# A change to a kernel

A Trainium2 kernel in raw Bass. Each change is traced through the code before it is run; then its result is given, and at the end why.

## The inputs

From the reference program:

~~~python
D_MODEL = 2048
BATCH = 1
SEQ = 512
DEPTH = 1
CHUNK = 64
D_MIX = D_MODEL
N_ATTN_HEADS = 16
HEAD_DIM = 64
D_ATTN = N_ATTN_HEADS * HEAD_DIM
D_RNN = D_MIX - D_ATTN
N_RNN_BLOCKS = 16
RNN_BLOCK = D_RNN // N_RNN_BLOCKS
RNN_CONV_W = 4
RG_C = 8.0
D_FF = 3 * D_MODEL
FFN_CONV_W = 3
Q_BLOCK = 128
EPS = 1e-6
D_IN = 3 * D_ATTN + N_ATTN_HEADS + 2 * D_RNN
SPLITS = (D_ATTN, 2 * D_ATTN, 3 * D_ATTN, 3 * D_ATTN + N_ATTN_HEADS, 3 * D_ATTN + N_ATTN_HEADS + D_RNN)
kernel_name = "fox_rglru_hymba_sandwich_block"
_drawn_inputs = setup_inputs
def setup_inputs(seed: int = 0) -> dict:
    key = jax.random.key(seed)
    ks = jax.random.split(key, 24)
    f32 = jnp.float32
    nrm = lambda k, shape, s: jax.random.normal(k, shape, f32) * s
    gain = lambda k, shape: 1.0 + 0.02 * jax.random.normal(k, shape, f32)
    L = DEPTH
    u = jax.random.uniform(ks[10], (L, D_RNN), f32, 0.9, 0.999)
    a0 = u ** (1.0 / RG_C)
    rg_lambda = jnp.log(a0) - jnp.log1p(-a0)
    return {
        "x": jax.random.normal(ks[0], (BATCH, SEQ, D_MODEL), f32),
        "norm_mix_pre": gain(ks[1], (L, D_MODEL)),
        "w_in": nrm(ks[2], (L, D_MODEL, D_IN), D_MODEL ** -0.5),
        "b_forget": 2.0 + 0.5 * jax.random.normal(ks[3], (L, N_ATTN_HEADS), f32),
        "conv_rnn_w": nrm(ks[4], (L, RNN_CONV_W, D_RNN), RNN_CONV_W ** -0.5),
        "conv_rnn_b": nrm(ks[5], (L, D_RNN), 0.01),
        "w_rg_a": nrm(ks[6], (L, N_RNN_BLOCKS, RNN_BLOCK, RNN_BLOCK), RNN_BLOCK ** -0.5),
        "b_rg_a": nrm(ks[7], (L, D_RNN), 0.01),
        "w_rg_x": nrm(ks[8], (L, N_RNN_BLOCKS, RNN_BLOCK, RNN_BLOCK), RNN_BLOCK ** -0.5),
        "b_rg_x": nrm(ks[9], (L, D_RNN), 0.01),
        "rg_lambda": rg_lambda,
        "norm_attn_out": gain(ks[11], (L, D_ATTN)),
        "norm_rnn_out": gain(ks[12], (L, D_RNN)),
        "w_out": nrm(ks[13], (L, D_MIX, D_MODEL), D_MIX ** -0.5),
        "norm_mix_post": gain(ks[14], (L, D_MODEL)),
        "norm_ffn_pre": gain(ks[15], (L, D_MODEL)),
        "w_gate": nrm(ks[16], (L, D_MODEL, D_FF), D_MODEL ** -0.5),
        "w_up": nrm(ks[17], (L, D_MODEL, D_FF), D_MODEL ** -0.5),
        "conv_ffn_w": nrm(ks[18], (L, FFN_CONV_W, D_FF), FFN_CONV_W ** -0.5),
        "conv_ffn_b": nrm(ks[19], (L, D_FF), 0.01),
        "w_down": nrm(ks[20], (L, D_FF, D_MODEL), D_FF ** -0.5),
        "norm_ffn_post": gain(ks[21], (L, D_MODEL)),
    }
def setup_inputs(seed=0):
    import zlib
    import numpy as np
    out = dict(_drawn_inputs(seed))
    spreads = {}
    factors = {'b_rg_a': 26.838,
     'b_rg_x': 8.0,
     'norm_attn_out': 16.333,
     'norm_rnn_out': 17.232,
     'norm_mix_post': 3.389,
     'norm_ffn_pre': 3.309,
     'conv_ffn_b': 22.862,
     'norm_ffn_post': 16.402}
    for name, (base, spread) in spreads.items():
        noise = np.random.default_rng([zlib.crc32(name.encode()), seed]).standard_normal(out[name].shape)
        drawn = base * np.exp(spread * noise) if base else spread * noise
        out[name] = __import__('jax').numpy.asarray(drawn.astype(out[name].dtype))
    for name, factor in factors.items():
        out[name] = (out[name] * factor).astype(out[name].dtype)
    return out
~~~

## The kernel

This version passes the check below. Parts that the changes do not touch are left out, as marked.

~~~python
from contextlib import ExitStack
import concourse.bass as bass
from concourse import mybir
F32 = mybir.dt.float32
F32R = mybir.dt.float32r
ALU = mybir.AluOpType
ACT = mybir.ActivationFunctionType
AXX = mybir.AxisListType.X
P = 128
S = 512
D = 2048
KT = D // P
# ... lines 13 to 18 left out
QT = S // P
UK = 8
UW = UK * P
# ... lines 22 to 25 left out
U_MIX = 2
U_OUT = U_MIX + PER_PAIR * NP
U_FF = U_OUT + 2 * KT
# ... lines 29 to 31 left out
U_FAST = U_FF + 4 * PLAIN
U_HID = U_FAST + 7 * NS
HS = S // 2
GROUPS = 4
PER_GROUP = FT // 2
NU = U_DOWN + GROUPS * PER_GROUP
N_OUT, N_FF, N_FAST, N_HID = U_OUT - U_MIX, U_FF - U_MIX, U_FAST - U_MIX, U_HID - U_MIX
CH = 3
CK = UK
PAIRS_OUT = KT // 2
ND = CH * PAIRS_OUT
# ... lines 43 to 51 stand in the diff
           ((0, 2), (1, 7), (2, 8), (5, 11), (3, 13), (4, 15), (6, 17)))
SQUARES_BY_ROUND = (0, 0, 0, 2, 5, 8, 10, 12, 14)
# ... lines 54 to 63 left out
MORE = (32, 64)
# ... lines 65 to 86 left out
AFTER_Y = 2 * KT
OPEN = 8
EARLY = 2
X1_STEPS = tuple((k, h) for h in range(2) for k in range(3)) + tuple((k, 2) for k in range(3, KT))
T_ORDER = (0, 1, 4, 5, 6, 7, 2, 3)
LINE = 64
LOG1P = [1.0 / n for n in (15, 13, 11, 9, 7, 5, 3)]
def word(t):
    return t.bitcast(F32)
def at_least(eng, sem, value):
    if isinstance(value, int) and value <= 0:
        return
    eng.wait_ge(sem, value)
# ... lines 100 to 112 left out
def block_kernel(nc, xT, par_d, weights, gate_w, out):
# ... lines 114 to 117 left out
    with ExitStack() as ctx:
        def sb_in(stack, name, shape, dt=F32):
            return stack.enter_context(nc.sbuf_tensor(name, [P, *shape], dt))
        def sb(name, shape, dt=F32):
            return sb_in(ctx, name, shape, dt)
        def sem(name):
            return ctx.enter_context(nc.semaphore(name))
# ... lines 125 to 127 left out
        cols = sb("cols", [2, QT])
        sb("four_cols", [QT])
        raw = sb("raw", [2, UW])
        ones = sb("ones", [P])
        rms = sb("rms", [S])
        sq = sb("sq", [2, S])
        std = sq[:, 1]
        acc = sb("acc", [S])
        ident = sb("ident", [P])
        even_odd = w_all[:, 0:4 * UW + 4 * LINE // 4].rearrange("p (b x) -> p b x", b=2)
        w_hi, w_lo = [[even_odd[:, :, S * c:S * c + S].rearrange("p b (a n) -> p a b n", n=P) for c in (2 + part, part)]
                      for part in range(2)]
        banks = [ctx.enter_context(nc.psum_tensor(f"bank{i}", [P, S], F32)) for i in range(8)]
        PJ, SB, PT = banks[0:2], banks[2:5], banks[5:8]
# ... lines 142 to 148 stand in the diff
        plain.close()
        act_hi = sb("act_hi", [KT, S], F32R)
# ... lines 151 to 195 left out
        start.close()
# ... lines 197 to 203 stand in the diff
        rms_b = sb_in(outp, "rms_b", [S])
        o1 = sb_in(outp, "o1", [S])
        o2 = sb_in(outp, "o2", [S])
        outp.close()
# ... lines 208 to 217 left out
        raw_s24 = sb_in(ffn, "raw_s24", [UW])
        pv = sb_in(ffn, "pv", [HS])
# ... lines 220 to 230 left out
        pu = sb_in(ffn, "pu", [HS])
        ffn.close()
        names = """par_landed hi_done split_done unit_used consts_set zeros_set
# ... lines 234 to 240 left out
            res_landed og_scaled x1_done x1_stored x1sq_done x1sum_ready
            gate_taken tap_done conv_done gelu_done h_done x1_gained t_formed t_hi_done t_split
            a11_landed a12_landed a22_landed s3_half s3_landed s2_done s4_done
            p1_copied pu_done pw_done c22_done c11_taken c12_done c21_done
            diag_done spread_done
# ... lines 246 to 252 stand in the diff
         wf_landed, wf_hi_done, wf_split, f_done, f_low_done, f_taken, f_ready, f_exp,
# ... lines 254 to 264 left out
         p1_copied, pu_done, pw_done, c22_done, c11_taken, c12_done, c21_done,
         diag_done, spread_done,
# ... lines 267 to 273 stand in the diff
        raw_landed = [sem(f"raw_landed{s}") for s in range(2)]
# ... lines 275 to 290 left out
        def col(name, i=0):
            c = COLS[name] + i
            return par[:, c:c + 1] if isinstance(c, int) else par[:, bass.ds(c, 1)]
        def tile_of(t, i, part=slice(0, P)):
# ... lines 295 to 301 left out
        def k_tiles(t):
            return t.rearrange("p (a b n) -> p a b n", b=2, n=P)
        def early(m, part):
            return k_tiles(w_early[:, m, part])
        def x1_cols(h):
            return slice(0, S) if h == 2 else slice(HS * h, HS * h + HS)
# ... lines 308 to 316 left out
        P00, P01, P10, P11 = [act_quadrant(r, n) for r in range(2) for n in range(2)]
        T0, T1, T2, T3 = [t_slot(t) for t in range(4)]
# ... lines 319 to 326 left out
            return last + 7 if c == CH - 1 and n == 6 else last + n
# ... lines 328 to 337 stand in the diff
            c, o = (i - NS) // PAIRS_OUT, (i - NS) % PAIRS_OUT
            u, n = U_DOWN + o // 2 * PER_GROUP + CK * c, o % 2 * 2 * P + r * P
            return weights[u:u + CK].rearrange("u p (t n) -> t p u n", t=2)[kh][:, :, n:n + P]
        def q_place(m):
            return (p1[:], pu[:]) if m < 2 else (sq[:, 0, 0:HS], sq[:, 0, HS:S])
# ... lines 343 to 348 left out
        def _(sp):
# ... lines 350 to 353 left out
            def opening_unit(m):
# ... lines 355 to 357 left out
                four = raw[:, m % 2].rearrange("p (i n) -> p i n", i=4)
# ... lines 359 to 383 left out
            with sp.Fori(1, NP) as p:
                for i, w in enumerate(PAIR_ORDER):
                    sp.wait_ge(split_done, p * PER_PAIR + (i - 1))
                    sp.dma_start(raw[:, i % 2], weights[bass.ds(p * PER_PAIR + (U_MIX + w), 1)].rearrange(
                        "a p n -> p (a n)")).then_inc(raw_landed[i % 2], 16)
            for c, parts in enumerate(OUT_PARTS):
                sp.wait_ge(split_done, N_OUT + c - 1)
                two = raw[:, c % 2].rearrange("p (t n) -> p t n", t=2)
                for half, k0, k1, at in parts:
                    src = weights[U_OUT:U_OUT + 4].rearrange("(t h) p n -> h p t n", h=2)[half]
                    sp.dma_start(two[:, :, P * at:P * (at + k1 - k0)], src[:, :, P * k0:P * k1]).then_inc(
                        raw_landed[c % 2], 16)
            def whole_units(t0, t1):
                with sp.Fori(t0, t1) as t:
                    for s in range(2):
# ... lines 399 to 417 stand in the diff
                    sp.wait_ge(split_done, splits(i, n))
# ... lines 419 to 422 left out
            for i in range(NF):
# ... lines 424 to 430 left out
                if i < NS:
                    sp.dma_start(raw_s1[:, i % 2], weights[u + 2]).then_inc(s1_half[i % 2], 16)
# ... lines 433 to 454 left out
                else:
                    sp.wait_ge(split_done, N_FAST)
                if i < NS:
                    sp.dma_start(raw[:, 1], weights[u + 1]).then_inc(a12_landed, 16)
                else:
                    sp.dma_start(in_k(raw[:, 1]), down_weights(i, 0, 1)).then_inc(a12_landed, 16)
# ... lines 461 to 464 left out
                if i < NS:
                    sp.dma_start(raw_a22[:], weights[u + 3]).then_inc(a22_landed, 16)
                else:
                    sp.dma_start(in_k(raw_a22[:]), down_weights(i, 1, 1)).then_inc(a22_landed, 16)
            for t in range(KT):
# ... lines 470 to 483 stand in the diff
            def load_gates(p):
# ... lines 485 to 489 left out
            pool.memset(ones[:], 1.0).then_inc(consts_set, 1)
            pool.memset(ident[:], 0.0).then_inc(zeros_set, 1)
            pool.memset(mask[:], 0.0).then_inc(zeros_set, 1)
            pool.memset(xr[:, 0:4], 0.0).then_inc(zeros_set, 1)
            pool.memset(acc[:], 0.0).then_inc(zeros_set, 1)
# ... lines 495 to 602 left out
            for i in range(NF):
# ... lines 604 to 626 left out
                    add_to_s1(i + 2)
# ... lines 628 to 636 stand in the diff
                act.wait_ge(raw_landed[s], (u - s) * 8 + (16 + more[s]))
                at_least(act, unit_used, u - 1)
                act.activation(w_hi[s], k_tiles(raw[:, s]), ACT.Copy).then_inc(hi_done, 1)
            def root(n, bank, dst, width=D):
                act.wait_ge(sum_done, n)
                act.activation(dst, bank[:], ACT.Sqrt, scale=1.0 / width, bias=eps[:, 0:1]).then_inc(std_done, 1)
            def pt_his(n, e):
                for b, (c, w) in enumerate(T_BANKS):
                    act.wait_ge(pt_done, n * 3 + (b + 1))
                    act.activation(pt_hi[e][:, c:c + w], HEAD_BANKS[e][b][:, 0:w], ACT.Copy).then_inc(pt_hi_done, 1)
# ... lines 647 to 838 left out
            act.wait_ge(raw_landed[0], (N_OUT + 6) * 8 + 16 + MORE[0])
            act.wait_ge(unit_used, N_OUT + 4)
            act.activation(w_hi[0], k_tiles(raw[:, 0]), ACT.Copy).then_inc(hi_done, 1)
            root(2, PT[1], rms_a[:], DA)
            root(3, PT[2], rms_b[:], DA)
            def out_square(t):
                act.wait_ge(o_done, t + 1)
                act.activation(sq[:, 0], o1[:], ACT.Square).then_inc(osq_done, 1)
            split(N_OUT + 7, 1)
            split(N_OUT + 8, 0)
            out_square(0)
            out_square(1)
            split(N_OUT + 9, 1)
            out_square(2)
# ... lines 853 to 879 stand in the diff
                act.activation(sq[:, 0, x1_cols(h)], o1[:, x1_cols(h)], ACT.Square).then_inc(osq_done, 1)
            def half_root(h, sums):
                q = slice(2 * h, 2 * h + 2)
                act.wait_ge(sum_done, 4 + h)
                act.activation(cols[:, 0, q], sums[:, 0:2], ACT.Sqrt, scale=1.0 / D, bias=eps[:, 0:1]).then_inc(std_done, 1)
# ... lines 885 to 891 stand in the diff
                act.wait_ge(x1_done, step + 1)
                act.activation(act_hi[:, k, c], x1[:, k, c], ACT.Copy, scale=col("g_ffn", k)).then_inc(act_hi_done, 1)
            def x1_whole(k):
                act.activation(og[:, k], x1[:, k], ACT.Square).then_inc(x1sq_done, 1)
                act.dma_start(out[:, k], x1[:, k]).then_inc(x1_stored, 16)
            last_square(0)
            half_root(0, SB[2])
            x1_hi(0)
            x1_hi(1)
# ... lines 901 to 907 stand in the diff
                x1_whole(k)
# ... lines 909 to 918 left out
            def gain_x1(i):
                k = T_ORDER[i]
                act.wait_ge(act_split, AFTER_Y + k + KT // 2 + 4)
# ... lines 922 to 1016 left out
            for i in range(NF):
# ... lines 1018 to 1040 left out
                if NS <= i < NS + 2 * PAIRS_OUT:
# ... lines 1042 to 1050 left out
                    act.activation(Y_STAGE[n % 2][0][:, 0:HS], banks[2 + 3 * (i % 2)][:, 0:HS], ACT.Copy).then_inc(
                        c11_taken, 1)
                hi(i + 1, 0)
                hi(i + 1, 1)
# ... lines 1055 to 1069 stand in the diff
            def split(u, s):
                dve.wait_ge(hi_done, u + 1)
                dve.tensor_tensor(w_lo[s], k_tiles(raw[:, s]), word(w_hi[s]), ALU.subtract).then_inc(split_done, 1)
            def lo_of_scaled(k, src, gain, n):
                dve.wait_ge(act_hi_done, n + 1)
                dve.scalar_tensor_tensor(out=tile_of(act_lo, k), in0=tile_of(src, k), scalar=col(gain, k),
                                         in1=word(tile_of(act_hi, k)), op0=ALU.mult,
                                         op1=ALU.subtract).then_inc(act_split, 1)
            def invert_root(n, dst, src, inverted):
                dve.wait_ge(std_done, n)
                dve.reciprocal(dst, src).then_inc(rms_set, 1)
                dve.wait_ge(rms_set, inverted)
            def invert_half(h):
                q, shape = slice(2 * h, 2 * h + 2), [P, QT // 2, P]
# ... lines 1084 to 1137 left out
            def logits(n, e, p, i0, i1):
# ... lines 1139 to 1145 left out
                for i, (qt, b, bc, c) in list(enumerate(S_SEGS))[i0:i1]:
# ... lines 1147 to 1155 left out
                    diag = sm[:, c + w - P:c + w]
# ... lines 1157 to 1404 left out
            def out_tile(t, s, after_taken=None):
                first, second = OUT_BANKS[s]
                if isinstance(t, int) and t == 0:
                    dve.wait_ge(unit_used, N_OUT + 5)
                else:
                    dve.wait_ge(unit_used, t * 2 + (N_OUT + 2))
                chain(dve.tensor_tensor(o1[:], first[:], rms_a[:], ALU.mult))
                dve.tensor_tensor(o2[:], second[:], rms_b[:], ALU.mult).then_inc(wo_taken, 1)
                if after_taken:
                    after_taken()
                dve.wait_ge(wo_taken, t + 1)
                dve.tensor_tensor(o1[:], o1[:], o2[:], ALU.add).then_inc(o_done, 1)
                dve.wait_ge(o_done, t + 1)
                dve.tensor_scalar(tile_of(og, t), o1[:], col("g_post", t), None, ALU.mult)
                dve.wait_ge(osq_done, t + 1)
                ins = dve.tensor_tensor(acc[:], acc[:], sq[:, 0], ALU.add)
                if isinstance(t, int) and t == KT - 2:
                    ins.then_inc(osum_ready, 1)
                    dve.wait_ge(osum_ready, 1)
                else:
                    chain(ins)
# ... lines 1426 to 1447 left out
            with dve.Fori(1, 3) as i:
                chain.loop(i - 1, 8)
                for m in range(4):
                    split(i * 8 + (N_OUT + 2 * m + 3), 1)
                    out_tile(i * 4 + m, m)
# ... lines 1453 to 1477 stand in the diff
                dve.wait_ge(og_scaled, step + 1)
                dve.tensor_tensor(x1[:, k, c], x1[:, k, c], og[:, k, c], ALU.add).then_inc(x1_done, 1)
            def x1_lo(step):
                k, h = X1_STEPS[step]
                c = x1_cols(h)
                dve.wait_ge(act_hi_done, 2 * KT + step + 1)
                dve.scalar_tensor_tensor(out=act_lo[:, k, c], in0=x1[:, k, c], scalar=col("g_ffn", k),
                                         in1=word(act_hi[:, k, c]), op0=ALU.mult, op1=ALU.subtract).then_inc(act_split, 1)
            dve.wait_ge(last_h0_made, 1)
# ... lines 1487 to 1493 left out
            dve.wait_ge(spread_done, 1)
# ... lines 1495 to 1503 left out
            x1_lo(2)
            invert_half(1)
            dve.wait_ge(spread_done, 2)
            scale_og(3)
            add_x1(3)
            scale_og(4)
            add_x1(4)
            x1_lo(3)
# ... lines 1512 to 1525 stand in the diff
                dve.wait_ge(unit_used, used)
                at_least(dve, conv_done, j)
# ... lines 1528 to 1698 left out
            def first_of_b(i):
# ... lines 1700 to 1707 left out
                ya, yb = y_pair(i)
# ... lines 1709 to 1766 left out
            for i in range(NF):
# ... lines 1768 to 1797 left out
                    add_y_square(k)
# ... lines 1799 to 1831 stand in the diff
                (ah, al), (bh, bl) = a, b
                pe.matmul(dst, ah, bh, start=start, stop=False, skip_group_check=goes_on)
                pe.matmul(dst, ah, bl, start=False, stop=False, skip_group_check=goes_on)
                return pe.matmul(dst, al, bh, start=False, stop=stop, skip_group_check=goes_on)
# ... lines 1836 to 1874 left out
            def spread(bank, n, c):
                pe.wait_ge(diag_done, n)
                pe.matmul(bank[:, c], ones[:], sq[:, 0, c], start=True, stop=True).then_inc(spread_done, 1)
            def score_parts(e, qt, b, bc):
                h = slice(HD * e, HD * e + HD)
                q, keys = slice(P * qt, P * qt + P), slice(0, P * (qt + 1))
                dst = HEAD_BANKS[e][b][:, bc:bc + P * (qt + 1)]
                return ((dst, q_hi[h, q], k_hi[h, keys]), (dst, q_hi[h, q], k_lo[h, keys]),
                        (dst, q_lo[h, q], k_hi[h, keys]))
            def scores(heads):
                for i, (qt, b, bc, _) in enumerate(S_SEGS):
                    last = {}
                    for t in range(3):
                        for e in heads:
                            dst, q, k = score_parts(e, qt, b, bc)[t]
# ... lines 1890 to 1893 left out
            def transposes(n, e):
                pe.wait_ge(probs_ready, n + 1)
                at_least(pe, pt_split, n * 3)
                for i, (j, b, bc, _) in enumerate(T_SEGS):
                    for qt in range(j, QT):
                        c = S_COL[qt] + P * j
                        dst = HEAD_BANKS[e][b][:, bc + P * (qt - j):bc + P * (qt - j) + P]
# ... lines 1901 to 2028 left out
            def out_half(t, s, half, middle=None):
                u = t * 2 + (N_OUT + half)
                unit_by_tokens(u, half, half, OUT_BANKS[s][half], True, True, middle)
# ... lines 2032 to 2073 left out
            with pe.Fori(1, KT // 4 - 1) as i:
                for m in range(4):
                    pe.wait_ge(wo_taken, i * 4 + (m - 3))
                    out_half(i * 4 + m, m, 0)
# ... lines 2078 to 2089 stand in the diff
                    ins = pe.matmul(bank[:, j:j + 1], src[:, HS * h + P * j:HS * h + P * j + P], ones[:, 0:1],
                                    start=first and j == 0, stop=last, skip_group_check=True)
                return ins
            def last_quarter(h, half, within=None):
# ... lines 2094 to 2100 left out
            def right_in_first(i):
# ... lines 2102 to 2105 left out
                if i == 6:
                    pe.wait_ge(osq_done, KT)
                    out_sums(0, sq[:, 0], False, True).then_inc(sum_done, 1)
# ... lines 2109 to 2112 left out
            last_quarter(0, 1).then_inc(last_h0_made, 1)
            pe.wait_ge(wo_taken, KT)
            last_quarter(1, 0, right_in_first).then_inc(unit_used, 1)
            last_quarter(1, 1, spread_in_second).then_inc(unit_used, 1)
# ... lines 2117 to 2123 stand in the diff
                    w = (early(m, 0)[:, c // 2, c % 2], early(m, 1)[:, c // 2, c % 2]) if m < EARLY else w_tile(m % 2, c)
                    if h == 2:
# ... lines 2126 to 2131 left out
            out_sums(1, acc, True, False)
            pe.wait_ge(osq_done, KT + 1)
            out_sums(1, sq[:, 0], False, True).then_inc(sum_done, 1)
# ... lines 2135 to 2141 stand in the diff
            x1_step(5)
            for k in range(3, KT):
# ... lines 2144 to 2151 left out
            tile(N_FF + 12, PT[2])
            pe.wait_ge(std_done, 6)
            tile(N_FF + 14, SB[2])
            pe.wait_ge(gate_taken, 3)
# ... lines 2156 to 2161 stand in the diff
                pe.wait_ge(split_done, splits(i, n))
                if i >= NS:
                    pe.wait_ge(tn_split, t_splits((i - NS) // PAIRS_OUT, n))
# ... lines 2165 to 2170 stand in the diff
            def unsplit_product(i, n, region, start):
                w, summed = k_tiles(RAW_OF[n](i)), operand(i, n)[3]
# ... lines 2173 to 2176 left out
                else:
                    landed, each = {0: (a11_landed, 16), 1: (s2_done, 1), 4: (a12_landed, 16), 6: (a22_landed, 16)}[n]
                    pe.wait_ge(landed, each * (i + 1))
                pe.wait_ge(t_landed[n], 16 * ((i - NS) // PAIRS_OUT) + 16)
                for k in range(UK):
                    last = pe.matmul(region, w[:, k // 2, k % 2], summed[:, k], start=start and k == 0, stop=k == UK - 1,
                                     skip_group_check=not start)
# ... lines 2184 to 2189 left out
            for i in range(NF):
# ... lines 2191 to 2201 left out
                if i > 1:
                    pe.wait_ge(c12_done, i - 1)
# ... lines 2204 to 2210 left out
                pe.wait_ge(p1_copied, i + 1)
                one_product(i, 4, a, False)
# ... lines 2213 to 2244 stand in the diff
    import numpy as np
    import concourse.bacc as bacc
# ... lines 2247 to 2259 left out
    weights = np.zeros((NU, P, UW), np.float32)
# ... lines 2261 to 2288 left out
~~~

## The check

Each version is built for the chip and then run in the instruction-level simulator with its race detector on. The run must end, and the outputs must be finite and agree with the reference within bounds. A version can fail by a data race, a semaphore race, a deadlock, NaN or inf, wrong values, a read of memory that it has not written, or a refusal by the build. The simulator fills memory that was never written with NaN and refuses most reads of bytes that still belong to an earlier tile. The race detector takes semaphore waits and drains, with what follows from them, as order. Queue order serves between TensorE's matmuls and transposes, except in the row-tile case below; on another engine it does not order a compute instruction's write after an earlier compute instruction's read, whatever the distance. It also counts as data races, when nothing orders them, two engines on one PSUM bank and 32-partition quadrant, reads included; two matmuls from different row tiles of one tiling mode into one bank and quadrant; and two Pool instructions in which different Q7 cores both read or both write the same 16 partitions, the cores being counted from each operand's start partition. A wait on an engine's compute instruction covers its earlier compute instructions. Most reads of SBUF or PSUM bytes last written under another tensor's name are refused, padding included.

## Change 1, to the kernel above

~~~diff
--- before.py
+++ after.py
@@ -43,9 +43,10 @@
 NF = NS + ND
 HT = FT // 2
 T_PLACE = {0: 0, 2: 1, 4: 2, 5: 3, 3: 4, 1: 5, 6: 6}
-ADD_BY_DVE = (15,)
-ADD_BY_PE = (1, 3, 5, 8, 10, 13)
-ADD_BY_POOL = (0, 2, 4, 6, 7, 9, 11, 12, 14)
+END_PARTS = tuple((t, 1) for t in range(6)) + tuple((t, 2) for t in range(6, KT)) + tuple((t, 0) for t in range(6))
+ADD_BY_DVE = (20, 21)
+ADD_BY_PE = (1, 3, 5, 7, 9, 11, 13, 16, 18)
+ADD_BY_POOL = (0, 2, 4, 6, 8, 10, 12, 14, 15, 17, 19)
 UNSPLIT = {NS: (1, 2, 3, 4, 6), NS + 1: (6,), NS + PAIRS_OUT: (3, 4, 6), NS + 2 * PAIRS_OUT: (3, 4, 6)}
 T_TURNS = (((0, -9), (5, 10), (1, 12), (2, 13), (3, 14), (4, 15), (6, 23)),
            ((0, 2), (1, 7), (2, 8), (5, 11), (3, 13), (4, 15), (6, 17)),
@@ -142,7 +143,7 @@
         HEAD_BANKS = (SB, PT)
         OUT_BANKS = ((SB[0], SB[1]), (SB[2], PJ[1]), (PJ[0], PT[0]), (PT[1], PT[2]))
         LAST_BANKS = ((PT[1], PT[2]), (SB[0], PT[2]))
-        ROOT_BANKS = (PJ[1], SB[2], PT[2])
+        ROOT_BANKS = (PJ[1], SB[2])
         plain = ExitStack()
         act_hi_f32 = sb_in(plain, "act_hi_f32", [KT, S])
         act_lo_f32 = sb_in(plain, "act_lo_f32", [KT, S])
@@ -197,7 +198,8 @@
         outp = ExitStack()
         sb_in(outp, "pad_of_w_early", [LINE // 4])
         w_early = sb_in(outp, "w_early", [EARLY, 2, UW], F32R)
-        sb_in(outp, "rest_of_y_t_place", [KT * S - LINE // 4 - EARLY * 2 * UW])
+        raw_early = sb_in(outp, "raw_early", [EARLY, UW])
+        sb_in(outp, "rest_of_y_t_place", [KT * S - LINE // 4 - EARLY * 3 * UW])
         og = sb_in(outp, "og", [KT, S])
         x1 = sb_in(outp, "x1", [KT, S])
         rms_a = sb_in(outp, "rms_a", [S])
@@ -246,7 +248,7 @@
             s_copied s_added te_ready tq_ready t3_ready te_stored to_stored tq_stored t3_stored
             th_done tn_split ysq2_done yacc_added root_done
             z_done x1_back taken_d taken_p taken_a pe_added
-            last_h0_made
+            last_h0_made root_kept
             stored dve_chain""".split()
         (par_landed, hi_done, split_done, unit_used, consts_set, zeros_set,
          act_hi_done, act_split, sq_done, sq_added, sums_cleared, sum_done, std_done, rms_set,
@@ -267,7 +269,7 @@
          s_copied, s_added, te_ready, tq_ready, t3_ready, te_stored, to_stored, tq_stored, t3_stored,
          th_done, tn_split, ysq2_done, yacc_added, root_done,
          z_done, x1_back, taken_d, taken_p, taken_a, pe_added,
-         last_h0_made,
+         last_h0_made, root_kept,
          stored, dve_chain) = [sem(n) for n in names]
         first_landed, first_hi_done, first_split = [sem(n) for n in ("first_landed", "first_hi_done", "first_split")]
         x_landed = [sem(f"x_landed{c}") for c in range(len(X_CHUNKS))]
@@ -328,10 +330,26 @@
         t2_flat = tsum_f32[:, 2].rearrange("p a k n -> p (a k n)")
         Y_TILES = [gb[:, 0:S], cv[:], up[:], sq[:, 0]] + [t2_flat[:, S * t:S * t + S] for t in range(8)] + [
             h_out[:, 0], h_out[:, 1], y_rest[:], rms[:]]
-        ADD_BANKS = (banks[5], banks[6], banks[7], banks[2], banks[4], banks[3])
+        ADD_BANKS = (banks[6], banks[7], banks[2], banks[4], banks[3])
+        END_SUMS, END_ROOTS = (banks[0], banks[5]), (banks[1], banks[0])
         Y_STAGE = ((rms[:], y_rest[:]), (h_out[:, 0], h_out[:, 1]))
         def x1_place(t):
             return (P11, T3)[t // 8][2 + t // 4 % 2][:, t % 4 * 2:t % 4 * 2 + 2]
+        def x1_half(t, h):
+            return (P11, T3)[t // 8][2 + t // 4 % 2][:, t % 4 * 2 + h]
+        def x1_pair_half(t, h):
+            return (P11, T3)[t // 8][2 + t // 4 % 2][:, t % 4 * 2 + h:t % 4 * 2 + h + 3:2]
+        def end_cols(h):
+            return slice(0, S) if h == 2 else slice(HS * h, HS * h + HS)
+        def end_x1(part):
+            t, h = END_PARTS[part]
+            return x1_place(t) if h == 2 else x1_half(t, h)
+        def end_y(part):
+            t, h = END_PARTS[part]
+            return in_two(Y_TILES[t]) if h == 2 else Y_TILES[t][:, end_cols(h)]
+        def end_bank(n):
+            bank = ADD_BANKS[n % len(ADD_BANKS)]
+            return in_two(bank[:]) if END_PARTS[ADD_BY_PE[n]][1] == 2 else bank[:, 0:HS]
         def in_two(t):
             return t.rearrange("p (a n) -> p a n", n=HS)
         def down_weights(i, r, kh):
@@ -399,19 +417,21 @@
                         sp.wait_ge(split_done, t * 2 + (s - 1))
                         sp.dma_start(raw[:, s], weights[bass.ds(t * 2 + (U_MIX + s), 1)].rearrange(
                             "a p n -> p (a n)")).then_inc(raw_landed[s], 16)
-            def opening_units(m, place):
-                s, half, c = m % 2, m // 4, m % 4 * 2 * P
+            def opening_units(m, dst, landed, parts=1):
+                half, c = m // 4, m % 4 * 2 * P
                 four = weights[U_FF:U_FF + OPEN].rearrange("(i h) p n -> h p i n", h=2)[half][:, :, c:c + 2 * P]
-                sp.wait_ge(split_done, place - 1)
-                sp.dma_start(raw[:, s].rearrange("p (i n) -> p i n", i=4), four).then_inc(raw_landed[s], 16)
-            whole_units((N_OUT + 4) // 2, (N_FF - 4) // 2)
+                dst = dst.rearrange("p (i n) -> p i n", i=4)
+                for n in range(parts):
+                    i = slice(4 // parts * n, 4 // parts * (n + 1))
+                    sp.dma_start(dst[:, i], four[:, i]).then_inc(landed, 16)
+            whole_units((N_OUT + 4) // 2, (N_FF - 8) // 2)
+            sp.wait_ge(act_split, AFTER_Y)
             for m in range(EARLY):
-                opening_units(m, N_FF - 4 + m)
-            for u in range(N_FF - 4, N_FF):
-                sp.wait_ge(split_done, u + EARLY - 1)
-                sp.dma_start(raw[:, u % 2], weights[U_MIX + u]).then_inc(raw_landed[u % 2], 16)
+                opening_units(m, raw_early[:, m], first_landed)
+            whole_units((N_FF - 8) // 2, N_FF // 2)
             for m in range(EARLY, OPEN):
-                opening_units(m, N_FF + m)
+                sp.wait_ge(split_done, N_FF + m - (3 if m < EARLY + 2 else 1))
+                opening_units(m, raw[:, m % 2], raw_landed[m % 2], 2 if m < EARLY + 2 else 1)
             whole_units((N_FF + OPEN) // 2, N_FAST // 2)
             def weights_read(i, n):
                 if split_here(i, n):
@@ -470,14 +490,19 @@
                 sp.wait_ge(x1_stored, 16 * KT)
                 sp.wait_ge(unit_used, N_FAST + 7 * (NF - 1) + 1 + t // 8)
                 sp.dma_start(x1_place(t), in_two(out[:, t])).then_inc(x1_back, 16)
-            for t in range(KT):
-                if t in ADD_BY_DVE:
-                    sp.wait_ge(taken_d, 1 + ADD_BY_DVE.index(t))
-                elif t in ADD_BY_PE:
-                    sp.wait_ge(taken_a, 1 + ADD_BY_PE.index(t))
-                else:
-                    sp.wait_ge(taken_p, 1 + ADD_BY_POOL.index(t))
-                sp.dma_start(in_two(out[:, t]), x1_place(t)).then_inc(stored, 16)
+            def part_added(part):
+                if part in ADD_BY_DVE:
+                    sp.wait_ge(taken_d, 1 + ADD_BY_DVE.index(part))
+                elif part in ADD_BY_PE:
+                    sp.wait_ge(taken_a, 1 + ADD_BY_PE.index(part))
+                else:
+                    sp.wait_ge(taken_p, 1 + ADD_BY_POOL.index(part))
+            for part, (t, h) in enumerate(END_PARTS):
+                part_added(part)
+                if h == 2:
+                    sp.dma_start(in_two(out[:, t]), x1_place(t)).then_inc(stored, 16)
+                elif t % 2:
+                    sp.dma_start(out[:, t - 1:t + 1, end_cols(h)], x1_pair_half(t - 1, h)).then_inc(stored, 16)
             sp.wait_ge(stored, 16 * KT)
         @block.gpsimd
         def _(pool):
@@ -628,9 +653,9 @@
                 if i == NS + 2 * PAIRS_OUT:
                     load_other_y()
             pool.wait_ge(x1_back, 16 * KT)
-            for t in ADD_BY_POOL:
-                pool.wait_ge(z_done, t + 1)
-                pool.tensor_tensor(x1_place(t), x1_place(t), in_two(Y_TILES[t]), ALU.add).then_inc(taken_p, 1)
+            for part in ADD_BY_POOL:
+                pool.wait_ge(z_done, part + 1)
+                pool.tensor_tensor(end_x1(part), end_x1(part), end_y(part), ALU.add).then_inc(taken_p, 1)
         @block.scalar
         def _(act):
             def split(u, s, more=MORE):
@@ -853,27 +878,19 @@
             split(N_OUT + 10, 0)
             out_square(3)
             def split_early(m):
-                place = N_FF - 4 + m
-                act.wait_ge(raw_landed[m % 2], (place - m % 2) * 8 + 16 + MORE[m % 2])
+                act.wait_ge(first_landed, 32 + 16 * EARLY)
                 act.wait_ge(act_split, AFTER_Y)
-                act.activation(early(m, 0), k_tiles(raw[:, m % 2]), ACT.Copy).then_inc(hi_done, 1)
-            def split_late(u):
-                act.wait_ge(raw_landed[u % 2], (u + EARLY - u % 2) * 8 + 16 + MORE[u % 2])
-                act.wait_ge(unit_used, u - 1)
-                act.activation(w_hi[u % 2], k_tiles(raw[:, u % 2]), ACT.Copy).then_inc(hi_done, 1)
+                act.activation(early(m, 0), k_tiles(raw_early[:, m]), ACT.Copy).then_inc(first_hi_done, 1)
             with act.Fori(4, KT - 4) as t:
                 split(t * 2 + (N_OUT + 3), 1)
                 out_square(t)
                 split(t * 2 + (N_OUT + 4), 0)
-            split(N_FF - 5, 1)
-            out_square(KT - 4)
-            split_early(0)
-            split_early(1)
-            split_late(N_FF - 4)
-            split_late(N_FF - 3)
-            out_square(KT - 3)
-            split_late(N_FF - 2)
-            split_late(N_FF - 1)
+            for t in range(KT - 4, KT - 2):
+                split(t * 2 + (N_OUT + 3), 1)
+                out_square(t)
+                split(t * 2 + (N_OUT + 4), 0)
+                split_early(t - (KT - 4))
+            split(N_FF - 1, 1)
             out_square(KT - 2)
             def last_square(h):
                 act.wait_ge(o_done, KT + h)
@@ -885,7 +902,10 @@
             def split_opening(m):
                 act.wait_ge(raw_landed[m % 2], (N_FF + m - m % 2) * 8 + 16 + MORE[m % 2])
                 act.wait_ge(unit_used, N_FF + m - 3)
-                act.activation(w_hi[m % 2], k_tiles(raw[:, m % 2]), ACT.Copy).then_inc(hi_done, 1)
+                act.activation(w_hi[m % 2], k_tiles(raw[:, m % 2]), ACT.Copy).then_inc(hi_done, 1 if m > EARLY else EARLY + 1)
+            def keep_root(h):
+                act.wait_ge(spread_done, h + 1)
+                act.activation(rms_a[:, x1_cols(h)], ROOT_BANKS[h][:, x1_cols(h)], ACT.Copy).then_inc(root_kept, 1)
             def x1_hi(step):
                 k, h = X1_STEPS[step]
                 c = x1_cols(h)
@@ -901,7 +921,9 @@
             last_square(1)
             x1_hi(2)
             half_root(1, PJ[0])
+            keep_root(0)
             split_opening(2)
+            keep_root(1)
             for step in range(3, 6):
                 x1_hi(step)
             for k in range(3):
@@ -1055,15 +1077,21 @@
             act.activation(cols[:, 0, 0:1], eps[:, 0:1], ACT.Sqrt)
             ya, yb = Y_TILES[KT - 2], Y_TILES[KT - 1]
             act.wait_ge(yacc_added, KT - 2)
-            for done, src, dst in ((c22_done, yb[:, HS:], pu[:]), (c11_taken, ya[:, 0:HS], sq[:, 1, 0:HS]),
-                                   (c12_done, ya[:, HS:], sq[:, 1, HS:S]), (c21_done, yb[:, 0:HS], pv[:])):
-                act.wait_ge(done, NF)
-                act.activation(dst, src, ACT.Square).then_inc(ysq2_done, 1)
+            act.wait_ge(c22_done, NF)
+            act.activation(pu[:], yb[:, HS:], ACT.Square).then_inc(ysq2_done, 1)
+            act.wait_ge(c11_taken, NF)
+            act.activation(sq[:, 1, 0:HS], ya[:, 0:HS], ACT.Square).then_inc(ysq2_done, 1)
+            act.wait_ge(c12_done, NF)
+            act.activation(sq[:, 1, HS:S], ya[:, HS:], ACT.Square).then_inc(ysq2_done, 1)
             act.wait_ge(sum_done, 7)
-            act.activation(cols[:, 0], banks[0][:, 0:QT], ACT.Sqrt, scale=1.0 / D).then_inc(root_done, 1)
-            for n, t in enumerate(ADD_BY_PE):
+            act.activation(cols[:, 0, 2:4], END_SUMS[0][:, 0:2], ACT.Sqrt, scale=1.0 / D).then_inc(root_done, 1)
+            act.wait_ge(c21_done, NF)
+            act.activation(pv[:], yb[:, 0:HS], ACT.Square).then_inc(ysq2_done, 1)
+            act.wait_ge(sum_done, 8)
+            act.activation(cols[:, 0, 0:2], END_SUMS[1][:, 0:2], ACT.Sqrt, scale=1.0 / D).then_inc(root_done, 1)
+            for n, part in enumerate(ADD_BY_PE):
                 act.wait_ge(pe_added, n + 1)
-                act.activation(x1_place(t), in_two(ADD_BANKS[n][:]), ACT.Copy).then_inc(taken_a, 1)
+                act.activation(end_x1(part), end_bank(n), ACT.Copy).then_inc(taken_a, 1)
         @block.vector
         def _(dve):
             chain = Chain(dve, dve_chain)
@@ -1453,25 +1481,23 @@
                     split(i * 8 + (N_OUT + 2 * m + 4), 0)
                 chain.end_loop(2)
             def split_early(m):
-                dve.wait_ge(hi_done, N_FF - 4 + m + 1)
-                dve.tensor_tensor(early(m, 1), k_tiles(raw[:, m % 2]), word(early(m, 0)), ALU.subtract).then_inc(split_done, 1)
-            def split_late(u):
-                dve.wait_ge(hi_done, u + EARLY + 1)
-                dve.tensor_tensor(w_lo[u % 2], k_tiles(raw[:, u % 2]), word(w_hi[u % 2]), ALU.subtract).then_inc(split_done, 1)
-            split(N_FF - 5, 1)
-            out_tile(KT - 4, 0)
-            split_early(0)
-            split_early(1)
-            split_late(N_FF - 4)
-            split_late(N_FF - 3)
-            out_tile(KT - 3, 1)
-            split_late(N_FF - 2)
-            split_late(N_FF - 1)
+                dve.wait_ge(first_hi_done, m + 2)
+                dve.tensor_tensor(early(m, 1), k_tiles(raw_early[:, m]), word(early(m, 0)), ALU.subtract).then_inc(first_split, 1)
+            def split_opening_2():
+                dve.wait_ge(hi_done, N_FF + 3)
+                dve.tensor_tensor(w_lo[0], k_tiles(raw[:, 0]), word(w_hi[0]), ALU.subtract).then_inc(split_done, EARLY + 1)
+            for t in range(KT - 4, KT - 2):
+                split(N_OUT + 2 * t + 3, 1)
+                out_tile(t, t % 4)
+                split(N_OUT + 2 * t + 4, 0)
+                split_early(t - (KT - 4))
+            split(N_FF - 1, 1)
             out_tile(KT - 2, 2)
             def scale_og(step):
                 k, h = X1_STEPS[step]
                 c = x1_cols(h)
-                dve.tensor_tensor(og[:, k, c], og[:, k, c], ROOT_BANKS[h][:, c], ALU.mult).then_inc(og_scaled, 1)
+                root = rms_a if h == 2 else ROOT_BANKS[h]
+                dve.tensor_tensor(og[:, k, c], og[:, k, c], root[:, c], ALU.mult).then_inc(og_scaled, 1)
             def add_x1(step):
                 k, h = X1_STEPS[step]
                 c = x1_cols(h)
@@ -1512,14 +1538,16 @@
             scale_og(5)
             add_x1(5)
             x1_lo(4)
-            dve.wait_ge(spread_done, 3)
+            dve.wait_ge(root_kept, 2)
             for k in range(3, KT):
                 if k == KT - 2:
                     last_gain(1)
                 scale_og(k + 3)
                 add_x1(k + 3)
                 x1_lo(k + 2)
-                if k >= 4 and k % 2 == 0:
+                if k == 4:
+                    split_opening_2()
+                elif k >= 4 and k % 2 == 0:
                     split(N_FF + k // 2, k // 2 % 2)
             x1_lo(KT + 2)
             def gate_in(j, bank, used):
@@ -1799,33 +1827,47 @@
                 c11_of(i)
                 if i + 1 < NF:
                     form_s2(i + 1)
+                else:
+                    dve.wait_ge(ysq2_done, KT - 2 + 1)
+                    dve.wait_ge(yacc_added, KT - 2)
+                    dve.tensor_tensor(acc[:, HS:], acc[:, HS:], pu[:], ALU.add).then_inc(yacc_added, 1)
+                    dve.wait_ge(ysq2_done, KT - 2 + 2)
+                    dve.tensor_tensor(acc[:, 0:HS], acc[:, 0:HS], sq[:, 1, 0:HS], ALU.add).then_inc(yacc_added, 1)
                 lo(i + 1, 0)
                 c12_of(i)
                 lo(i + 1, 1)
-            dve.wait_ge(ysq2_done, KT - 2 + 1)
-            dve.wait_ge(yacc_added, KT - 2)
-            dve.tensor_tensor(acc[:, HS:], acc[:, HS:], pu[:], ALU.add).then_inc(yacc_added, 1)
             dve.wait_ge(ysq2_done, KT - 2 + 3)
             dve.wait_ge(yacc_added, KT - 1)
-            dve.tensor_tensor(acc[:], acc[:], sq[:, 1], ALU.add).then_inc(yacc_added, 1)
+            dve.tensor_tensor(acc[:, HS:], acc[:, HS:], sq[:, 1, HS:S], ALU.add).then_inc(yacc_added, 1)
+            def end_diagonal(turn, h):
+                q = slice(2 * h, 2 * h + 2)
+                dve.wait_ge(root_done, turn + 1)
+                chain(dve.reciprocal(cols[:, 1, q], cols[:, 0, q]))
+                shape = [P, QT // 2, P]
+                dve.tensor_tensor(raw_s24[:, end_cols(h)].rearrange("p (a b) -> p a b", a=QT // 2),
+                                  ident[:].unsqueeze(1).broadcast_to(shape),
+                                  cols[:, 1, q].unsqueeze(2).broadcast_to(shape), ALU.mult).then_inc(diag_done, 1)
+            def end_scale(part):
+                t, h = END_PARTS[part]
+                c = end_cols(h)
+                y = Y_TILES[t][:, c]
+                dve.scalar_tensor_tensor(out=y, in0=y, scalar=col("g_ffn_post", t), in1=END_ROOTS[0 if h == 1 else 1][:, c],
+                                         op0=ALU.mult, op1=ALU.mult).then_inc(z_done, 1)
+            end_diagonal(0, 1)
             c21_of(NF - 1)
-            dve.wait_ge(root_done, 1)
-            chain(dve.reciprocal(cols[:, 1], cols[:, 0]))
-            diag, shape = raw_s24[:, 0:S], [P, QT // 2, P]
-            for n in range(2):
-                dve.tensor_tensor(diag[:, HS * n:HS * n + HS].rearrange("p (a b) -> p a b", a=QT // 2),
-                                  ident[:].unsqueeze(1).broadcast_to(shape),
-                                  cols[:, 1, QT // 2 * n:QT // 2 * n + QT // 2].unsqueeze(2).broadcast_to(shape),
-                                  ALU.mult).then_inc(diag_done, 1)
             dve.wait_ge(x1_back, 16 * KT)
-            dve.wait_ge(spread_done, 5)
-            for t in range(KT):
-                y = Y_TILES[t]
-                dve.scalar_tensor_tensor(out=y, in0=y, scalar=col("g_ffn_post", t), in1=banks[1][:], op0=ALU.mult,
-                                         op1=ALU.mult).then_inc(z_done, 1)
-                if t in ADD_BY_DVE:
-                    dve.wait_ge(z_done, t + 1)
-                    dve.tensor_tensor(x1_place(t), x1_place(t), in_two(y), ALU.add).then_inc(taken_d, 1)
+            dve.wait_ge(spread_done, 3)
+            for part in range(3):
+                end_scale(part)
+            end_diagonal(1, 0)
+            for part in range(3, 6):
+                end_scale(part)
+            dve.wait_ge(spread_done, 4)
+            for part in range(6, len(END_PARTS)):
+                end_scale(part)
+            for part in ADD_BY_DVE:
+                dve.wait_ge(z_done, part + 1)
+                dve.tensor_tensor(end_x1(part), end_x1(part), end_y(part), ALU.add).then_inc(taken_d, 1)
         @block.tensor
         def _(pe):
             def product(dst, a, b, start, stop, goes_on=False):
@@ -2078,12 +2120,10 @@
                     out_half(i * 4 + m, m, 1)
             for t in range(KT - 4, KT - 1):
                 pe.wait_ge(wo_taken, t - 3)
-                for half in range(2):
-                    if t == KT - 2:
-                        pe.wait_ge(split_done, N_FF - 4 + half + EARLY + 1)
-                    out_half(t, t % 4, half)
+                out_half(t, t % 4, 0)
+                out_half(t, t % 4, 1)
             pe.wait_ge(wo_taken, KT - 4)
-            pe.wait_ge(split_done, N_FF + EARLY)
+            pe.wait_ge(split_done, N_FF)
             def out_sums(h, src, first, last):
                 bank = (SB[2], PJ[0])[h]
                 for j in range(2):
@@ -2117,7 +2157,10 @@
             def x1_step(step):
                 k, h = X1_STEPS[step]
                 m, kt = k // 2, k % 2
-                pe.wait_ge(split_done, N_FF - 4 + m + 1 if m < EARLY else N_FF + m + 1)
+                if m < EARLY:
+                    pe.wait_ge(first_split, m + 2)
+                else:
+                    pe.wait_ge(split_done, N_FF + m + 1)
                 pe.wait_ge(act_split, AFTER_Y + step + 1)
                 for i, bank in enumerate((SB[0], SB[1], PT[0], PT[1])):
                     c = 2 * i + kt
@@ -2135,7 +2178,6 @@
             x1_step(1)
             spread(ROOT_BANKS[1], 2, x1_cols(1))
             pe.wait_ge(wo_taken, KT + 2)
-            spread(ROOT_BANKS[2], 2, x1_cols(2))
             x1_step(2)
             x1_step(3)
             x1_step(4).then_inc(unit_used, 1)
@@ -2156,6 +2198,14 @@
             tile(N_FF + 16, PJ[0])
             pe.wait_ge(h_done, 3)
             tile(N_FF + 18, PJ[1])
+            def half_sums(turn, src, start, stop):
+                for j in range(2):
+                    last = pe.matmul(END_SUMS[turn][:, j:j + 1], src[:, P * j:P * j + P], ones[:, 0:1],
+                                     start=start and j == 0, stop=stop, skip_group_check=True)
+                return last
+            def right_sums():
+                pe.wait_ge(yacc_added, KT + 1)
+                half_sums(0, acc[:, HS:], True, True).then_inc(sum_done, 1)
             def fast_product(i, n, region, start):
                 hi, lo = w_slot(7 * i + n)
                 t_hi, t_lo = operand(i, n)[0:2]
@@ -2165,6 +2215,8 @@
                 for turn, k in enumerate(T_ORDER):
                     if (i, n) == (0, 1):
                         pe.wait_ge(t_split, turn + 1)
+                    if (i, n, turn) == (NF - 1, 6, 5):
+                        right_sums()
                     last = product(region, (hi[:, k // 2, k % 2], lo[:, k // 2, k % 2]), (t_hi[:, k], t_lo[:, k]),
                                    start and turn == 0, turn == UK - 1, not start)
                 last.then_inc(unit_used, 1)
@@ -2213,32 +2265,35 @@
                 pe.wait_ge(c22_done, i + 1)
                 one_product(i, 5, c, False)
                 one_product(i, 6, b, False)
-            def column_sums(src, j0, j1, stop):
-                for j in range(j0, j1):
-                    last = pe.matmul(banks[0][:, j:j + 1], src[:, P * (j - j0):P * (j - j0) + P], ones[:, 0:1],
-                                     start=src is acc and j == 0, stop=stop, skip_group_check=True)
-                return last
+            def end_spread(turn, c):
+                pe.wait_ge(diag_done, 3 + turn)
+                pe.matmul(END_ROOTS[turn][:, c], ones[:], raw_s24[:, c], start=True, stop=True).then_inc(spread_done, 1)
             def place_x1(n):
-                pe.matmul(in_two(ADD_BANKS[n][:]), ident[:], x1_place(ADD_BY_PE[n]), start=True, stop=False)
-            pe.wait_ge(yacc_added, KT)
-            column_sums(acc, 0, QT, False)
+                at_least(pe, taken_a, n - len(ADD_BANKS) + 1)
+                pe.matmul(end_bank(n), ident[:], end_x1(ADD_BY_PE[n]), start=True, stop=False)
+            def add_y(n):
+                part = ADD_BY_PE[n]
+                pe.wait_ge(z_done, part + 1)
+                pe.matmul(end_bank(n), ident[:], end_y(part), start=False, stop=True).then_inc(pe_added, 1)
+            end_spread(0, end_cols(1))
+            pe.wait_ge(c21_done, NF - 1)
+            half_sums(1, acc, True, False)
+            pe.wait_ge(ysq2_done, KT - 2 + 4)
+            half_sums(1, pv, False, True).then_inc(sum_done, 1)
             pe.wait_ge(x1_back, 16 * KT)
-            pe.wait_ge(c21_done, NF - 1)
             place_x1(0)
-            pe.wait_ge(ysq2_done, KT - 2 + 4)
-            column_sums(pv, 0, QT // 2, True).then_inc(sum_done, 1)
+            add_y(0)
             place_x1(1)
-            for n in range(2):
-                c = slice(HS * n, HS * n + HS)
-                pe.wait_ge(diag_done, 3 + n)
-                pe.matmul(banks[1][:, c], ones[:], raw_s24[:, c], start=True, stop=True).then_inc(spread_done, 1)
+            pe.wait_ge(c21_done, NF)
             place_x1(2)
-            pe.wait_ge(c21_done, NF)
-            for n, t in enumerate(ADD_BY_PE):
-                pe.wait_ge(z_done, t + 1)
-                pe.matmul(ADD_BANKS[n][:], ident[:], Y_TILES[t], start=False, stop=True).then_inc(pe_added, 1)
-                if n + 3 < len(ADD_BY_PE):
-                    place_x1(n + 3)
+            end_spread(1, slice(0, S))
+            add_y(1)
+            add_y(2)
+            place_x1(3)
+            for n in range(3, len(ADD_BY_PE)):
+                add_y(n)
+                if n + 1 < len(ADD_BY_PE):
+                    place_x1(n + 1)
 def kernel(x, norm_mix_pre, w_in, b_forget, conv_rnn_w, conv_rnn_b, w_rg_a, b_rg_a, w_rg_x, b_rg_x, rg_lambda,
            norm_attn_out, norm_rnn_out, w_out, norm_mix_post, norm_ffn_pre, w_gate, w_up, conv_ffn_w, conv_ffn_b,
            w_down, norm_ffn_post):
~~~

### Trace

1. Hunks in order.
- Constants: END_PARTS has 6+10+6 = 22 parts. The adders are redistributed.
- ROOT_BANKS loses PT[2]. `raw_early` is carved from the y_t place. `root_kept` is new.
- ADD_BANKS becomes banks 6,7,2,4,3. END_SUMS is banks 0,5 and END_ROOTS is banks 1,0.
- SP: early opening units go to `raw_early` on `first_landed`, opening units 2 and 3 come in two DMAs, and the stores are by part.
- Pool adds by part.
- ACT: `split_early`, `hi_done` +3, `keep_root` into rms_a, end squares and two roots.
- DVE: `split_early`, `split_done` +3, `scale_og` from rms_a for h=2, end reordered in halves.
- PE: waits renumbered, third spread dropped, `right_sums` inside the last product, new ending.

2. Partition of the parts. DVE has 20,21; PE has 1,3,5,7,9,11,13,16,18; Pool has the other 11. The sum is 22 with no overlap. Stores: 10 whole tiles and 3+3 pairs make 16, so `stored` reaches 16*KT. For t-1=2, h=1 the slice is 5:8:2, giving indices 5 and 7, inside the 8 entries.

3. `raw_early` space. The rest is 8192-16-6144 = 2032 elements, so og keeps its offset. The DMA waits `act_split` ≥ 32 and follows units gated on `split_done` near N_FF-10, when out tiles are well under way. It is written under its own name before ACT reads it. ACT waits `first_landed` ≥ 32+32. The base of 32 and the earlier single steps of `first_hi_done` and `first_split` are set in lines left out.

4. Ring counts. With N_FF = N_OUT+32, ACT splits units 27,28 at t=12, 29,30 at t=13, then 31, and DVE takes the same order. After unit N_FF-1, `raw_landed[s]` is N_FF*8+MORE[s]. Opening 2 adds 32, and the wait is (N_FF+2)*8+16+MORE[0], which is equal. Slot 1 matches too. SP waits `split_done` ≥ N_FF-1 for m=2 and N_FF for m=3, so each slot is free. Opening 2 moves `hi_done` and `split_done` from N_FF to N_FF+3, so m=4's wait for N_FF+3 fits.

5. Is a compute increment of 3 refused? The Trainium skill's overview says compute semaphores increment by 1, and no printed line shows a builder check of it. This remains a minor doubt.

6. Removed spread into PT[2]. DVE's steps 6 and later now read rms_a after `dve.wait_ge(root_kept, 2)`. `spread_done` totals 2, and the end waits 3 and 4 agree. rms_a's last out-projection reads precede `o_done` KT+1, which `last_square(1)` waits on, so ACT's overwrite is ordered.

7. `keep_root` reads PSUM on ACT, and DVE's `scale_og` reads the same banks. Are the two engines ordered?
- h=0, bank PJ[1]: DVE reads it in steps 0, 1, 2. ACT runs `x1_hi(2)`, which waits `x1_done` ≥ 3, before `keep_root(0)`. Each `add_x1` waits `og_scaled`, so all three DVE reads are finished. This one is ordered.
- h=1, bank SB[2]: ACT's printed order is `keep_root(0)`, `split_opening(2)`, `keep_root(1)`, then `x1_hi(3)`. `keep_root(1)` waits only `spread_done` ≥ 2. The split before it waits `raw_landed[0]` and `unit_used` ≥ N_FF-1, neither of which comes from DVE's step 3.
- DVE runs `dve.wait_ge(spread_done, 2)`, `scale_og(3)`, `add_x1(3)`, `scale_og(4)`, `add_x1(4)`, `x1_lo(3)`. Steps 3 and 4 have h=1, so both read `ROOT_BANKS[1][:, HS:S]`, which is SB[2], on all 128 partitions.

8. Search for an edge closing step 7. From DVE to ACT: the first wait that covers `scale_og(3)` is `x1_done` ≥ 4 in `x1_hi(3)`, after `keep_root(1)`. From ACT to DVE: the first wait that covers `keep_root(1)` is `act_hi_done` ≥ 2*KT+4 in `x1_lo(3)`, after `scale_og(3)` and `scale_og(4)`. `root_kept` ≥ 2 comes later still. Only `scale_og(5)` is ordered. PE's `spread_done` 2 releases both engines together and sets nothing between them. The lines involved are contiguous in the diff and excerpt, so no hidden wait fits between them. The skill's PSUM page states that a ScalarE read with a VectorE read on one bank and quadrant raises PSUM_COLLISION, and the check counts it. The finding is an unordered two-engine access to SB[2].

9. PE against `keep_root(1)`. Tile N_FF+14 reuses SB[2] after x1 steps whose `act_split` follows `root_kept` 2, so that write is safe.

10. End sums. `yacc_added` goes 14, 15 (right, pu), 16 (left), 17 (right, sq). `right_sums` waits 17. For that, DVE runs `c12_of(NF-1)`, which precedes product 6 only if c12 needs product 5 or earlier; its body is left out. The squares pair correctly: pu with sq right, and sq left with pv. Bank 0 was already written before `c21_of(NF-1)` in the old order.

11. End banks. Bank 5 is used after `c21_done` NF-1, banks 6 and 7 likewise, and bank 2 after `c21_done` NF. Bank 6 is reused at n=5 after `taken_a` 1. `end_spread(1)` overwrites bank 0 after `diag_done` 4, which follows ACT's first root. The wait chain is right_sums, root 1, diagonal 3, c21, pv, sum 8, root 2, diagonal 4, spread 4. It has no cycle.

12. Forecast. The counts and the ending hold on the printed lines. The increment of 3 and the bodies left out are only doubts. The missing order between ACT's `keep_root(1)` and DVE's `scale_og(3)` and `scale_og(4)` on SB[2] exists on every schedule, because the detector goes by waits. A data race of the PSUM bank kind is expected first.

Verdict before the run: it fails with a data race (chance of passing: 6 in 100).

### Result

The version failed with a data race.

~~~text
PsumBankConflict: PSUM bank conflict (core 0): Activation READ(bank4) and the earlier DVE READ(bank4) both use PSUM bank 4, partitions 0-31, and nothing orders them: the earlier instruction is DVE instruction #854 and engine Activation is only synchronized with DVE instructions through #853.
Prior Instruction I-6095 : DVE TensorTensor wait:S[spread_done]>=2 out=[dt.float32@og_set+256:[[8192, 128], [1, 256]]] in=[dt.float32@og_set+256:[[8192, 128], [1, 256]], dt.float32@bank4_set+256:[[512, 128], [1, 256]]] op=AluOpType.mult  update:S[og_scaled]++1
Current Instruction I-2730 : ACT Activation wait:S[spread_done]>=2 out=[dt.float32@rms_a_set+256:[[512, 128], [1, 256]]] in=[dt.float32@bank4_set+256:[[512, 128], [1, 256]], 0, 1, 0] func=ActivationFunctionType.Copy  update:S[root_kept]++1
~~~

## Trying a fix

Steps 7 and 8 found this. Bank4 is `SB[2]`. DVE #854, offset 256, is `scale_og(3)`; the ACT copy is `keep_root(1)`. Moving `keep_root(1)` behind `x1_hi(5)` supplies `x1_done` ≥ 6, which covers `scale_og(3)`, `scale_og(4)` and `scale_og(5)`.

~~~diff
--- before.py
+++ after.py
@@ -924,7 +924,7 @@
             keep_root(0)
             split_opening(2)
-            keep_root(1)
             for step in range(3, 6):
                 x1_hi(step)
+            keep_root(1)
             for k in range(3):
                 x1_whole(k)
~~~

`x1_hi(5)` waits for `add_x1(5)`, itself behind all three DVE reads of `SB[2]`, and later steps read `rms_a` after `root_kept` 2. No cycle arises: DVE completes `add_x1(5)` and `x1_lo(4)` before that wait, and both need only `x1_hi(3)` and `x1_hi(4)`. No count or space changes. PE's `x1_step(5)` still follows `root_kept` 2 through `x1_lo(5)`. The remaining risk is a second fault in the new ending, whose left-out bodies cannot be checked. Chance of passing: 82 in 100.

The patched version passed the check.

The run confirms that with `keep_root(1)` behind `x1_hi(5)` the whole program passes; the patched version was not run on a chip. This cures the fault and keeps every part of the change. It gives up the freedom of the copy to run before the `x1_hi` steps 3 to 5. A wait for `x1_done` ≥ 5 just before `keep_root(1)` would also serve, as `scale_og(5)` already follows `x1_lo(3)` (not run).

## Why change 1 failed

The rule is in the check: two engines on one PSUM bank and quadrant need an order, reads included. The Trainium skill's PSUM page agrees: such overlapping ScalarE and VectorE reads raise `PSUM_COLLISION`, end with status 1004 and mostly return wrong data, so on a chip the run would go wrong whenever the two overlap. Before the change ACT did not read the spread roots at all: `scale_og` for h=2 took a third spread in `PT[2]`. ACT's earlier read of `SB[2]`, in `half_root(0, SB[2])`, takes the sums and not the spread.

The trace in hindsight. Steps 7 and 8 decided it. Recounted: X1_STEPS 3, 4 and 5 have h=1; `x1_lo(3)` waits 2*KT+4; in the failing version `scale_og(5)` alone of the three came after that wait. The counts in steps 2, 3, 4, 10 and 11 also come out the same (22 parts, 2032 elements, N_FF*8+32, 17, `taken_a` 1).

Step 3's base of 32 on `first_landed` and step 10's place of `c12_of(NF-1)` rested on left-out lines. The patched version keeps both, as well as the increment of 3 doubted in step 5, so the simulator check accepts them; nothing about the chip follows.

To carry over. When a change adds an access to a PSUM bank on a second engine, look for an order, by waits or drains and what follows from them, between it and every access that the first engine makes to that bank and quadrant, reads included; one semaphore value that releases both does not order them. If a wait is added for this, check that no access it needs stands behind a wait for something that comes later on the new reader's own queue. A wait for something earlier on that queue does no harm: `add_x1(5)` stands behind `x1_lo(3)`, which waits for `x1_hi(3)`.
